# Pacing and placement of the background index-score job among the K, V and Q projections

A Trainium2 kernel in Tile, reviewed for correctness before it was run.

## The reference

~~~python
import math
import jax, jax.numpy as jnp
from jax import lax
import numpy as np
D_MODEL = 2048
BATCH = 1
SEQ = 256
DEPTH = 1
SSM_WIDTH = D_MODEL // 2
SSM_GROUP_CH = 16
SSM_GROUPS = SSM_WIDTH // SSM_GROUP_CH
SSM_STATE = 64
N_HEADS = 8
HEAD_DIM = 128
N_KV_HEADS = 2
GQA_GROUP = N_HEADS // N_KV_HEADS
ATTN_WIDTH = N_HEADS * HEAD_DIM
KV_WIDTH = N_KV_HEADS * HEAD_DIM
MIX_WIDTH = SSM_WIDTH + ATTN_WIDTH
N_IDX_HEADS = 16
IDX_DIM = 64
INDEX_TOPK = 256
Q_BLOCK = 128
D_FF = 5632
CONV_WIDTH = 3
LN_EPS = 1e-5
DEEPNORM_ALPHA = (2.0 * DEPTH) ** 0.25
DEEPNORM_BETA = (8.0 * DEPTH) ** -0.25
IN_SPLITS = (SSM_WIDTH, ATTN_WIDTH, KV_WIDTH, KV_WIDTH, N_IDX_HEADS * IDX_DIM, IDX_DIM, N_IDX_HEADS)
N_IN = sum(IN_SPLITS)
kernel_name = "hymba_s5_dsa_alibi_convffn_deepnorm"
def _layer_norm(x, g, b):
    xf = x.astype(jnp.float32)
    mu = jnp.mean(xf, axis=-1, keepdims=True)
    xc = xf - mu
    var = jnp.mean(xc * xc, axis=-1, keepdims=True)
    y = xc * lax.rsqrt(var + LN_EPS) * g.astype(jnp.float32) + b.astype(jnp.float32)
    return y.astype(x.dtype)
def _complex_linear_combine(left, right):
    a1r, a1i, b1r, b1i = left
    a2r, a2i, b2r, b2i = right
    ar = a2r * a1r - a2i * a1i
    ai = a2r * a1i + a2i * a1r
    br = a2r * b1r - a2i * b1i + b2r
    bi = a2r * b1i + a2i * b1r + b2i
    return (ar, ai, br, bi)
def _s5_mixer(u, a_re, a_im, log_dt, b_re, b_im, c_re, c_im, d, w_glu, b_glu):
    bsz, seq, _ = u.shape
    f32 = jnp.float32
    uf = u.astype(f32).reshape(bsz, seq, SSM_GROUPS, SSM_GROUP_CH)
    a_re = a_re.astype(f32)
    a_im = a_im.astype(f32)
    dt = jnp.exp(log_dt.astype(f32))[:, None]
    mag = jnp.exp(dt * a_re)
    ang = dt * a_im
    abar_re = mag * jnp.cos(ang)
    abar_im = mag * jnp.sin(ang)
    num_re = abar_re - 1.0
    num_im = abar_im
    den = a_re * a_re + a_im * a_im
    f_re = (num_re * a_re + num_im * a_im) / den
    f_im = (num_im * a_re - num_re * a_im) / den
    b_re = b_re.astype(f32)
    b_im = b_im.astype(f32)
    bbar_re = f_re[..., None] * b_re - f_im[..., None] * b_im
    bbar_im = f_re[..., None] * b_im + f_im[..., None] * b_re
    bu_re = jnp.einsum('bsgh,gph->bsgp', uf, bbar_re)
    bu_im = jnp.einsum('bsgh,gph->bsgp', uf, bbar_im)
    a_full_re = jnp.broadcast_to(abar_re, bu_re.shape)
    a_full_im = jnp.broadcast_to(abar_im, bu_re.shape)
    _, _, h_re, h_im = lax.associative_scan(
        _complex_linear_combine, (a_full_re, a_full_im, bu_re, bu_im), axis=1)
    y = (jnp.einsum('bsgp,ghp->bsgh', h_re, c_re.astype(f32))
         - jnp.einsum('bsgp,ghp->bsgh', h_im, c_im.astype(f32))
         + d.astype(f32) * uf)
    y = jax.nn.gelu(y.reshape(bsz, seq, SSM_WIDTH), approximate=False).astype(u.dtype)
    return y * jax.nn.sigmoid(y @ w_glu + b_glu)
def _alibi_slopes():
    h = jnp.arange(1, N_HEADS + 1, dtype=jnp.float32)
    return jnp.exp2(-8.0 * h / N_HEADS)
def _dsa_attention(q, k, v, q_idx, k_idx, w_idx):
    bsz, seq = q.shape[0], q.shape[1]
    n_keep = min(INDEX_TOPK, seq // 4)
    n_blocks = seq // Q_BLOCK
    slopes = _alibi_slopes().reshape(N_KV_HEADS, GQA_GROUP)
    key_pos = jnp.arange(seq, dtype=jnp.int32)
    scale = HEAD_DIM ** -0.5
    def to_blocks(a):
        return a.reshape(bsz, n_blocks, Q_BLOCK, *a.shape[2:]).swapaxes(0, 1)
    def block_fn(args):
        qb, qib, wb, blk = args
        t = blk * Q_BLOCK + jnp.arange(Q_BLOCK, dtype=jnp.int32)
        rel = jax.nn.relu(jnp.einsum('bqhd,bsd->bqhs', qib, k_idx))
        idx_score = jnp.einsum('bqh,bqhs->bqs', wb, rel).astype(jnp.float32)
        causal = key_pos[None, :] <= t[:, None]
        idx_score = jnp.where(causal[None], idx_score, -jnp.inf)
        _, sel = lax.top_k(idx_score, n_keep)
        valid = sel <= t[None, :, None]
        kg = jax.vmap(lambda kb, ib: kb[ib])(k, sel)
        vg = jax.vmap(lambda vb, ib: vb[ib])(v, sel)
        qg = qb.reshape(bsz, Q_BLOCK, N_KV_HEADS, GQA_GROUP, HEAD_DIM)
        logits = jnp.einsum('bqcgd,bqkcd->bqcgk', qg, kg).astype(jnp.float32) * scale
        dist = (t[None, :, None] - sel).astype(jnp.float32)
        logits = logits - slopes[None, None, :, :, None] * dist[:, :, None, None, :]
        logits = jnp.where(valid[:, :, None, None, :], logits, -jnp.inf)
        probs = jax.nn.softmax(logits, axis=-1).astype(vg.dtype)
        o = jnp.einsum('bqcgk,bqkcd->bqcgd', probs, vg)
        return o.reshape(bsz, Q_BLOCK, ATTN_WIDTH)
    out = lax.map(block_fn, (to_blocks(q), to_blocks(q_idx), to_blocks(w_idx),
                             jnp.arange(n_blocks, dtype=jnp.int32)))
    return out.swapaxes(0, 1).reshape(bsz, seq, ATTN_WIDTH)
def _conv_ffn(x, w_up, w_gate, conv_w, conv_b, w_down):
    seq = x.shape[1]
    h = x @ w_up
    hp = jnp.pad(h, ((0, 0), (CONV_WIDTH - 1, 0), (0, 0)))
    hc = conv_b + sum(conv_w[i] * hp[:, i:i + seq] for i in range(CONV_WIDTH))
    return (jax.nn.gelu(hc, approximate=False) * (x @ w_gate)) @ w_down
def setup_inputs(seed: int = 0) -> dict:
    key = jax.random.key(seed)
    ks = jax.random.split(key, 24)
    f32 = jnp.float32
    L = DEPTH
    def nrm(k, shape, scale):
        return jax.random.normal(k, shape, f32) * scale
    n = jnp.arange(SSM_STATE, dtype=f32)
    G, P, HG = SSM_GROUPS, SSM_STATE, SSM_GROUP_CH
    return {
        "x": nrm(ks[0], (BATCH, SEQ, D_MODEL), 1.0),
        "w_in": nrm(ks[1], (L, D_MODEL, N_IN), D_MODEL ** -0.5),
        "ssm_a_re": -0.5 * jnp.exp(nrm(ks[2], (L, G, P), 0.02)),
        "ssm_a_im": math.pi * n + nrm(ks[3], (L, G, P), 0.02),
        "ssm_log_dt": jax.random.uniform(ks[4], (L, G), f32, math.log(1e-3), math.log(1e-1)),
        "ssm_b_re": nrm(ks[5], (L, G, P, HG), (2.0 * HG) ** -0.5),
        "ssm_b_im": nrm(ks[6], (L, G, P, HG), (2.0 * HG) ** -0.5),
        "ssm_c_re": nrm(ks[7], (L, G, HG, P), P ** -0.5),
        "ssm_c_im": nrm(ks[8], (L, G, HG, P), P ** -0.5),
        "ssm_d": nrm(ks[9], (L, G, HG), 1.0),
        "w_glu": nrm(ks[10], (L, SSM_WIDTH, SSM_WIDTH), SSM_WIDTH ** -0.5),
        "b_glu": nrm(ks[11], (L, SSM_WIDTH), 0.01),
        "w_out": nrm(ks[12], (L, MIX_WIDTH, D_MODEL), MIX_WIDTH ** -0.5 * DEEPNORM_BETA),
        "ln1_g": 1.0 + nrm(ks[13], (L, D_MODEL), 0.02),
        "ln1_b": nrm(ks[14], (L, D_MODEL), 0.02),
        "w_up": nrm(ks[15], (L, D_MODEL, D_FF), D_MODEL ** -0.5),
        "w_gate": nrm(ks[16], (L, D_MODEL, D_FF), D_MODEL ** -0.5),
        "conv_w": nrm(ks[17], (L, CONV_WIDTH, D_FF), CONV_WIDTH ** -0.5),
        "conv_b": nrm(ks[18], (L, D_FF), 0.01),
        "w_down": nrm(ks[19], (L, D_FF, D_MODEL), D_FF ** -0.5 * DEEPNORM_BETA),
        "ln2_g": 1.0 + nrm(ks[20], (L, D_MODEL), 0.02),
        "ln2_b": nrm(ks[21], (L, D_MODEL), 0.02),
    }
def reference(x, w_in, ssm_a_re, ssm_a_im, ssm_log_dt, ssm_b_re, ssm_b_im, ssm_c_re,
              ssm_c_im, ssm_d, w_glu, b_glu, w_out, ln1_g, ln1_b, w_up, w_gate,
              conv_w, conv_b, w_down, ln2_g, ln2_b):
    bsz, seq, _ = x.shape
    split_at = [int(s) for s in np.cumsum(IN_SPLITS)[:-1]]
    idx_w_scale = (N_IDX_HEADS ** -0.5) * (IDX_DIM ** -0.5)
    h = x
    for l in range(DEPTH):
        proj = h @ w_in[l]
        u_ssm, q, k, v, qi, ki, wi = jnp.split(proj, split_at, axis=-1)
        q = q.reshape(bsz, seq, N_HEADS, HEAD_DIM)
        k = k.reshape(bsz, seq, N_KV_HEADS, HEAD_DIM)
        v = v.reshape(bsz, seq, N_KV_HEADS, HEAD_DIM)
        qi = qi.reshape(bsz, seq, N_IDX_HEADS, IDX_DIM)
        wi = wi * idx_w_scale
        y_ssm = _s5_mixer(u_ssm, ssm_a_re[l], ssm_a_im[l], ssm_log_dt[l], ssm_b_re[l],
                          ssm_b_im[l], ssm_c_re[l], ssm_c_im[l], ssm_d[l], w_glu[l], b_glu[l])
        y_attn = _dsa_attention(q, k, v, qi, ki, wi)
        mix = jnp.concatenate([y_ssm.astype(h.dtype), y_attn.astype(h.dtype)], axis=-1) @ w_out[l]
        h = _layer_norm(DEEPNORM_ALPHA * h + mix, ln1_g[l], ln1_b[l])
        f = _conv_ffn(h, w_up[l], w_gate[l], conv_w[l], conv_b[l], w_down[l])
        h = _layer_norm(DEEPNORM_ALPHA * h + f, ln2_g[l], ln2_b[l])
    return h
_drawn_inputs = setup_inputs
def setup_inputs(seed=0):
    import zlib
    import numpy as np
    out = dict(_drawn_inputs(seed))
    spreads = {}
    factors = {'ssm_a_re': 64.0,
     'ssm_a_im': 47.944,
     'ssm_log_dt': 50.008,
     'ssm_b_re': 64.0,
     'ssm_b_im': 64.0,
     'ssm_c_re': 64.0,
     'ssm_c_im': 64.0,
     'b_glu': 64.0,
     'conv_b': 8.0,
     'ln2_g': 8.271,
     'ln2_b': 7.952}
    for name, (base, spread) in spreads.items():
        noise = np.random.default_rng([zlib.crc32(name.encode()), seed]).standard_normal(out[name].shape)
        drawn = base * np.exp(spread * noise) if base else spread * noise
        out[name] = __import__('jax').numpy.asarray(drawn.astype(out[name].dtype))
    for name, factor in factors.items():
        out[name] = (out[name] * factor).astype(out[name].dtype)
    return out
~~~

## The kernel before

This version passed the check below.

Parts that the change does not touch are left out, as marked.

~~~python
import math
from contextlib import ExitStack
import numpy as np
import concourse.bass as bass
import concourse.tile as tile
from concourse import mybir
from concourse._compat import with_exitstack
F32 = mybir.dt.float32
F32R = mybir.dt.float32r
I32 = mybir.dt.int32
AF = mybir.ActivationFunctionType
ALU = mybir.AluOpType
AX = mybir.AxisListType
PSUM = bass.MemoryType.PSUM
P = 128
S = 256
D = 2048
NF = 44
ALPHA = 2.0 ** 0.25
EPS = 1e-5
NEG = -1e30
OUT = -3e38
MAGIC = 1.5 * 2.0 ** 23
N_KEEP = 64
SCALE = 128.0 ** -0.5
WARM = 16
SSM_FROM = 6
LEAD = 5
LAG = 5
PACE = 4
BY_DMA = range(0)
PRM = {}
# ... lines 33 to 37 left out
NPRM = _o
CST = {}
# ... lines 40 to 44 left out
NCST = _o
CST_FIRST = CST["twice"][0]
# ... lines 47 to 67 left out
def block_kernel(ctx: ExitStack, tc: tile.TileContext, x_t, x_n, prm_d, cst_d, ssm_d, w_u_d, w_in_d, w_kw_d, w_v_d,
                 w_glu_d, w_out_d, w_up_d, w_gate4_d, w_gate_d, w_down_d, ln_d, out_d):
    nc = tc.nc
    V, A, G, T = nc.vector, nc.scalar, nc.gpsimd, nc.tensor
    def pool(name, bufs=1, **kw):
        return tc.tile_pool(name=name, bufs=bufs, **kw)
# ... lines 74 to 86 left out
    halves = [w_u_d[i] for i in range(12)]
    for n, src in enumerate(order):
        if n == 36:
            halves_before_spare = len(halves)
# ... lines 91 to 97 left out
    def load():
        src = halves[state["next"]]
        raw = wraw.tile([P, 1024], F32, name="raw")
        nc.sync.dma_start(out=raw[:, :src.shape[1]], in_=src)
        n = state["next"]
        raws.append((raw, src.shape[1], special.get(n), src if n in BY_DMA else None))
        state["next"] += 1
    def fetch():
        with tc.high_priority():
            if not raws:
                load()
            raw, w, own, src = raws.pop(0)
            h = own[0]() if own else wh.tile([P, 1024], F32R, name="wh")
            A.activation(h[:, :w], raw[:, :w], AF.Copy)
            l = own[1]() if own else wl.tile([P, 1024], F32R, name="wl")
            if src is None:
                last_wl[:] = [V.tensor_sub(l[:, :w], raw[:, :w], h[:, :w].bitcast(F32)).ins]
            else:
                A.activation(l[:, :w], raw[:, :w], AF.Copy, scale=-1.0)
                G.dma_start(out=l[:, :w], in_=src, accum_op=ALU.add)
        ready.append((h, l))
    def next_half():
        while len(ready) < state["ahead"] and state["next"] < len(halves):
            fetch()
        return ready.pop(0)
    background = []
    def add_bg(gen, every):
        background.append([gen, every, 0])
    def pump():
        for job in list(background):
# ... lines 128 to 138 left out
    tables = []
    def in_turn(*args, **kw):
        if tables:
            with tc.issue_after(tables[-1]):
                ins = A.activation(*args, **kw)
        else:
            ins = A.activation(*args, **kw)
        tables.append(ins.ins)
    def split(h, l, src):
        A.activation(h, src, AF.Copy)
        V.tensor_sub(l, src, h.bitcast(F32))
    def mm3(out, lh, rh, start, stop):
        T.matmul(out, lhsT=lh[0], rhs=rh[0], start=start, stop=False)
        T.matmul(out, lhsT=lh[1], rhs=rh[0], start=False, stop=False)
        return T.matmul(out, lhsT=lh[0], rhs=rh[1], start=False, stop=stop).ins
    def act_tiles(what):
        return [ahl.tile([P, 4, 2, S], F32R, name=f"{what}{j}", tag=f"hl{j}") for j in range(4)]
    def both_parts(tiles):
        return [(t[:, :, 0, :], t[:, :, 1, :]) for t in tiles]
    def wide_half(out, half, tiles, kh):
        def passes(low):
            for k in range(8):
                r = tiles[(kh * 8 + k) // 4][:, k % 4]
                yield low, half[low][:, k * P:(k + 1) * P], r[:, 0] if low else r
        steps = list(passes(1)) + list(passes(0)) if kh else list(passes(0)) + list(passes(1))
        for i, (low, w, r) in enumerate(steps):
            ins = T.matmul(out[:, 0] if low else out, lhsT=w, rhs=r, start=kh == 0 and i == 0, stop=kh == 1 and i == 15)
        return ins.ins
    def add_parts(t, hi, lo):
        A.activation(t, lo, AF.Copy)
        V.tensor_tensor(t, t, hi, op=ALU.add)
    def kt_of(tiles, kt):
        h, l = tiles[kt // 4]
        return h[:, kt % 4, :], l[:, kt % 4, :]
    prm = const.tile([P, NPRM], F32, name="prm")
    cst = const.tile([P, NCST], F32, name="cst")
    pre = ctx.enter_context(ExitStack())
    proj = pre.enter_context(pool("proj"))
    tmp = ExitStack()
    at = ctx.enter_context(pool("att", side="right"))
    st = tmp.enter_context(pool("ssmt", side="right"))
    x_tiles = act_tiles("x")
    xt = both_parts(x_tiles)
    raw_b = st.tile([P, 2, 512], F32, name="raw_b", tag="t3")
    raw_c = proj.tile([P, 2, 512], F32, name="raw_c", tag="kv")
    xraw = [proj.tile([P, 1024], F32, name=f"xraw{j}", tag=("qi0", "qi1", "q0", "q1")[j]) for j in range(4)]
    def load_x(j, c=slice(0, 1024)):
        with tc.high_priority():
            nc.sync.dma_start(out=xraw[j][:, c], in_=x_t[:, j * 1024 + c.start:j * 1024 + c.stop])
            h, l = (t[:, c.start // S:c.stop // S] for t in xt[j])
            split(h, l, xraw[j][:, c].rearrange("p (a b) -> p a b", b=S))
    def load_some(t, src, lo, hi):
        nc.sync.dma_start(out=t[:, lo:hi], in_=src[:, lo:hi])
    first_loads = ExitStack()
    first_loads.enter_context(tc.manual_schedule(engines={mybir.EngineType.SP}))
    pieces = [slice(0, 512), slice(512, 1024)]
    def by_pieces(n):
        with tc.high_priority():
            raw, h, l = wraw.tile([P, 1024], F32, name="raw"), wh.tile([P, 1024], F32R, name="wh"), wl.tile([P, 1024], F32R, name="wl")
        ready.append((h, l))
        for c in pieces:
            yield
            with tc.high_priority():
                load_some(raw, halves[n], c.start, c.stop)
                split(h[:, c], l[:, c], raw[:, c])
# ... lines 204 to 209 left out
        load_x(0, c)
        next(first_halves[0], None)
    for g in first_halves[1:]:
        for _ in pieces:
            next(g, None)
    load_some(prm, prm_d, PRM["d"][0], NPRM)
    for c in pieces:
        load_x(1, c)
    fetch()
    load()
    load_x(2)
    load()
    load_x(3)
    load()
    def pc(name, i=None):
        o, w = PRM[name]
        return prm[:, o:o + w] if i is None else prm[:, o + i:o + i + 1]
    def cc(name, i=None):
        o, w = CST[name]
        return cst[:, o:o + w] if i is None else cst[:, o + i:o + i + 1]
    ident = cc("ident")
    ps = pre.enter_context(pool("ps", space=PSUM))
    def acc_tile():
        return ps.tile([P, 512], F32, name="acc", bufs=2)
    def misc_tile():
        return ps.tile([P, 512], F32, name="misc", bufs=2)
    pb = ExitStack()
    psb = pb.enter_context(pool("psb", space=PSUM))
    warm = st.tile([P, 1024], mybir.dt.bfloat16, name="warm", tag="ustk")[:, :512]
    V.memset(warm, 1.0)
    wp = misc_tile()
    for _ in range(WARM):
        T.matmul(wp, lhsT=warm[:, :P], rhs=warm, start=True, stop=True)
    def ws_tile(evac, m=P):
        acc = acc_tile()[:m, :S]
        for kt in range(16):
            if kt % 8 == 0:
                half = next_half()
            c = (kt % 8) * m
            mm3(acc, (half[0][:, c:c + m], half[1][:, c:c + m]), kt_of(xt, kt), kt == 0, kt == 15)
            pump()
        with tc.high_priority():
            return evac(acc)
    evacs = []
    def proj_tile(name, t=None):
        if t is None:
            t = proj.tile([P, S], F32, name=name)
        evacs.append(ws_tile(lambda acc: A.activation(t, acc[:, :S], AF.Copy)).ins)
        return t
    def proj_four(name):
        t = proj.tile([P, 4, S], F32, name=name)
        return [proj_tile(name, t[:, i]) for i in range(4)]
    ut, yt, hs = [], [], {}
    def u_tile(ct, acc):
        t = proj.tile([P, 2, P], F32, name=f"u{ct}")
        A.activation(t.rearrange("p two k -> p k two"), acc.rearrange("p (k two) -> p k two", two=2), AF.Copy)
        ut.append(t)
    bu = psb.tile([P, 2, 2, 512], F32, name="bu")
    accs = [a[:, :S] for a in [acc_tile(), acc_tile()] + [bu[:, i, j] for i in range(2) for j in range(2)]]
    for n in range(12):
        q, pair = divmod(n, 3)
        half = next_half()
        if n == 5:
            load_some(cst, cst_d, 0, CST_FIRST)
            load_some(raw_b.rearrange("p a b -> p (a b)"), ssm_d[:, :1024], 0, 1024)
        if n == 7:
            load_some(raw_c.rearrange("p a b -> p (a b)"), ssm_d[:, 1024:], 0, 1024)
            load_some(cst, cst_d, CST_FIRST, NCST)
        for t in range(2):
            for k in range(4):
                c = slice((4 * t + k) * P, (4 * t + k + 1) * P)
                mm3(accs[2 * pair + t], (half[0][:, c], half[1][:, c]), kt_of(xt, 4 * q + k), q == 0 and k == 0, q == 3 and k == 3)
        if q == 3:
            with tc.high_priority():
                for t in range(2):
                    u_tile(2 * pair + t, accs[2 * pair + t])
    first_loads.close()
    sc = ExitStack()
    ssmc = sc.enter_context(pool("ssmc"))
    bt = ssmc.tile([P, 8, 2, 2, P], F32, name="bt")
    cbd = [ssmc.tile([P, 32, 32], F32, name=f"cbd{i}") for i in range(4)]
    dfull = ssmc.tile([P, 8, 4, 32], F32, name="dfull")
    f2 = ssmc.tile([P, 32], F32, name="f2")
    r2 = ssmc.tile([P, 32], F32, name="r2")
    tab = [ssmc.tile([P, 2, 512], F32, name=n) for n in ("cos0", "sin0")]
    def by_pair(out, a, bi, row):
        for s_ in range(2):
            for ch in range(4):
                i = bi * 8 + ch * 2 + s_
                ins = A.activation(out[:, s_, ch * 128:(ch + 1) * 128], row, AF.Copy, scale=a[:, i:i + 1])
        return ins.ins
    def angles(bi, c, s):
        by_pair(c, f2, bi, cc("iota"))
        V.tensor_scalar(s, c, MAGIC, MAGIC, op0=ALU.add, op1=ALU.subtract)
        V.tensor_tensor(c, c, s, op=ALU.subtract)
        in_turn(s, c, AF.Sin, scale=2.0 * math.pi)
        A.activation(c, c, AF.Abs)
        in_turn(c, c, AF.Sin, scale=-2.0 * math.pi, bias=cc("halfpi"))
        return tables[-1]
    small = [at.tile([P, w // 32, 32], F32, name=f"small{i}", tag=t, bufs=n)
             for t, w, n in (("rel", 512, 2), ("score", S, 2), ("kbdl", 512, 1)) for i in range(n)]
    small = [t[:, i] for t in small for i in range(t.shape[1])]
    def t32(dt=F32):
# ... lines 313 to 329 left out
    def round_of(a, k):
        y = ts(a, k, ALU.mult)
        return ts(y, MAGIC, ALU.add, MAGIC, ALU.subtract, y)
    def exp_parts(a):
        a = ts(a, 88.0, ALU.min, -100.0, ALU.max)
# ... lines 335 to 361 left out
    sh = t32()
    in_turn(sh, tha, AF.Sin, scale=0.5)
    den = tt(tt(a_re, a_re, ALU.mult), tt(a_im, a_im, ALU.mult), ALU.add)
    rd = t32()
# ... lines 366 to 375 left out
    fr = tt(tt(tt(nr, a_re, ALU.mult), tt(ni, a_im, ALU.mult), ALU.add), rd, ALU.mult)
    fi = tt(tt(tt(ni, a_re, ALU.mult), tt(nr, a_im, ALU.mult), ALU.subtract), rd, ALU.mult)
    frs = tt(fr, sg, ALU.mult)
    fis = tt(fi, sg, ALU.mult)
# ... lines 380 to 385 left out
    for what, u_, v_ in (("b", st.tile([P, 2, 32, 16], F32, name="uvB", tag="t5"), st.tile([P, 2, 32, 16], F32, name="oB", tag="t1a")),
                         ("c", proj.tile([P, 2, 32, 16], F32, name="uvC", tag="q0"), proj.tile([P, 2, 32, 16], F32, name="oC", tag="q1"))):
# ... lines 388 to 399 left out
    def blockdiag(dst, src):
        for g in range(2):
            ins = A.activation(dst[:, :, g * 16:g * 16 + 16], src, AF.Copy, scale=cc("mg", g))
        return ins.ins
    bbd = [st.tile([P, 32, 2, 32], F32, name=f"bbd{i}", tag=("cs", "t12b")[i]) for i in range(2)]
    bA = cmul("b", fr, b_re, fi, b_im, ALU.subtract)
    blockdiag(bbd[0][:, :, 0, :], bA)
    bB = cmul("b", frs, b_im, fis, b_re, ALU.add)
    blockdiag(bbd[1][:, :, 0, :], bB)
    bC = cmul("b", ar, bA, ai, bB, ALU.subtract, b_re)
    blockdiag(bbd[0][:, :, 1, :], bC)
    bD = cmul("b", ar, bB, ai, bA, ALU.add, b_im)
    last_b = blockdiag(bbd[1][:, :, 1, :], bD)
    with tc.issue_after(last_b):
        last_angle = angles(0, *tab)
    for ct in range(8):
        tp = misc_tile()
        for h in range(2):
            for ri in range(2):
                k = (h * 2 + ri) * P
                pr = ct * 4 + h * 2
                T.transpose(tp[:, k:k + P], bbd[ri][:, pr:pr + 2].rearrange("p a b c -> p (a b c)"), ident)
        A.activation(bt[:, ct].rearrange("p a b c -> p (a b c)"), tp, AF.Copy)
    def direct():
        with tc.issue_after(last_wl[0]):
            V.tensor_tensor(cn, c_im, bc(nsg), op=ALU.mult)
            own = [(cbd[0], c_re), (cbd[1], cn), (cbd[2], cmul("c", ar, c_re, ai, cn, ALU.add)),
                   (cbd[3], cmul("c", ar, cn, ai, c_re, ALU.subtract))]
        for dst, src in own:
            with tc.issue_after(last_angle):
                blockdiag(dst, src)
            yield
        dp = misc_tile()
        for ct in range(8):
            for q in range(4):
                o = dp[32 * q:32 * q + 32, ct * 32:ct * 32 + 32]
                pr = ct * 4 + q
                T.matmul(o, lhsT=bbd[0][:, pr, 0, :], rhs=cbd[0][:, pr, :], start=True, stop=False)
                T.matmul(o, lhsT=bbd[1][:, pr, 0, :], rhs=cbd[1][:, pr, :], start=False, stop=True)
            yield
        dm = proj.tile([P, 8, 32], F32, name="dm", tag="kw")
        V.tensor_tensor(dm, cc("m32").unsqueeze(1).broadcast_to([P, 8, 32]),
                        pc("d").unsqueeze(2).broadcast_to([P, 8, 32]), op=ALU.mult)
        V.tensor_tensor(dm, dm, dp[:, :256].rearrange("p (a b) -> p a b", b=32), op=ALU.add)
        for q in range(4):
            A.activation(dfull[:, :, q, :], dm, AF.Copy, scale=cc("mq", q))
    def ssm_in(bi):
        ustk = st.tile([P, 2, 2, P], F32, name="ustk")
        for c in range(2):
            for h in range(2):
                for sd in range(2):
                    q = 2 * h + sd
                    for e in range(2):
                        r = 64 * sd + 32 * e
                        nc.sync.dma_start(out=ustk[r:r + 32, c, h, :], in_=ut[2 * bi + c][32 * q:32 * q + 32, 1 - e, :])
        def t4(name):
            return st.tile([P, 2, 512], F32, name=name)
        if bi == 0:
            c, s = tab
        else:
            cs = st.tile([P, 2, 2, 512], F32, name="cs")
            c, s = cs[:, 0], cs[:, 1]
            angles(bi, c, s)
        dec = t4("dec")
        with tc.issue_after(last_angle):
            by_pair(dec, r2, bi, cc("after0"))
        yield
        bu = psb.tile([P, 2, 2, 512], F32, name="bu")
        for c_ in range(2):
            for h in range(2):
                k = (c_ * 2 + h) * 128
                for sd in range(2):
                    r = slice(64 * sd, 64 * sd + 64)
                    for ri in range(2):
                        T.matmul(bu[:, sd, ri, k:k + 128], lhsT=bt[r, 2 * bi + c_, h, ri, :], rhs=ustk[r, c_, h, :],
                                 start=True, stop=True)
                        yield
        bre, bim = bu[:, :, 0, :], bu[:, :, 1, :]
        t3, t5 = t4("t3"), t4("t5")
        if bi % 2 == 0:
            t1, t2 = t4("t1a"), t4("t2a")
        else:
            t12 = st.tile([P, 2, 2, 512], F32, name="t12b")
# ... lines 483 to 487 left out
        V.tensor_tensor(t1, t1, t2, op=ALU.add)
        V.tensor_tensor(t3, t3, t5, op=ALU.subtract)
        fl = lambda t: t.rearrange("p q k -> p (q k)")
        V.tensor_tensor_scan(fl(t2), fl(dec), fl(t1), initial=0.0, op0=ALU.mult, op1=ALU.add)
        V.tensor_tensor_scan(fl(t5), fl(dec), fl(t3), initial=0.0, op0=ALU.mult, op1=ALU.add)
        V.tensor_tensor(t1, t2, c, op=ALU.mult)
        V.tensor_tensor(t3, t5, s, op=ALU.mult)
        V.tensor_tensor(t1, t1, t3, op=ALU.subtract)
        V.tensor_tensor(t2, t2, s, op=ALU.mult)
        V.tensor_tensor(t5, t5, c, op=ALU.mult)
        V.tensor_tensor(t2, t2, t5, op=ALU.add)
        hs[bi] = (t1, t2)
        yield
    def ssm_out(bi):
        hv = hs[bi]
        yp = misc_tile().rearrange("p (c e k) -> p c e k", c=2, e=2)
        for c_ in range(2):
            ct = 2 * bi + c_
            dd = st.tile([P, P], F32, name="dd")
            with tc.issue_after(last_angle):
                A.activation(dd, ident, AF.Copy, scale=pc("d", ct))
            for e in (1, 0):
                lead = dd if e else dfull[:, ct].rearrange("p a b -> p (a b)")
                T.matmul(yp[:, c_, e, :], lhsT=lead, rhs=ut[ct][:, e, :], start=True, stop=False)
                yield
                k1 = 1 - e
                for ri in range(2):
                    for q in range(4):
                        k = (c_ * 2 + q // 2) * 128
                        T.matmul(yp[32 * q:32 * q + 32, c_, e, k1:], lhsT=cbd[k1 * 2 + ri][:, ct * 4 + q, :],
                                 rhs=hv[ri][:, q % 2, k:k + 128 - k1], start=False, stop=ri == 1)
                    yield
        for c_ in range(2):
            y = proj.tile([P, S], F32, name=f"y{2 * bi + c_}", tag=f"u{2 * bi + c_}")
            A.activation(y.rearrange("p (k e) -> p e k", e=2), yp[:, c_], AF.Copy)
            yt.append(y)
        yield
    def ssm():
        yield from ssm_in(0)
        yield from direct()
        for bi in range(4):
            for _ in range(PACE):
                yield
            if bi < 3:
                yield from ssm_in(bi + 1)
            for _ in range(PACE):
                yield
            yield from ssm_out(bi)
    ssm_job = ssm()
    for ct in range(6, 8):
        if ct == SSM_FROM:
            add_bg(ssm_job, 1)
        ws_tile(lambda acc: u_tile(ct, acc))
    def index_four(name, low_tag):
        parts = [proj.tile([P, 4, S], F32R, name=name + n, tag=tag) for n, tag in (("h", name), ("l", low_tag))]
        tiles = [(parts[0][:, i], parts[1][:, i]) for i in range(4)]
        for h, l in tiles:
            ws_tile(lambda acc: split(h, l, acc[:, :S]))
        return tiles
    qit = index_four("qi0", "qi0l") + index_four("qi1", "q1")
    kw = proj.tile([P, S], F32, name="kw")[0:80]
    ws_tile(lambda acc: A.activation(kw, acc, AF.Copy), m=80)
    kbd = []
    wi = [proj.tile([P, 16], F32, name=f"wi{b}") for b in range(2)]
    nm = []
    def indexer():
        kp = misc_tile()
        T.matmul(kp[:, :S], lhsT=cc("twice")[0:64, :], rhs=kw[0:64, :], start=True, stop=True)
        kbd.append(st.tile([P, 2, S], F32R, name="kbdh", tag="ustk"))
        kbd.append(at.tile([P, 2, S], F32R, name="kbdl"))
        for e in range(2):
            own = cc("mg")[:, e:e + 1]
            A.activation(kbd[0][:, e], kp[:, :S], AF.Copy, scale=own)
            V.scalar_tensor_tensor(kbd[1][:, e], kp[:, :S], own, kbd[0][:, e].bitcast(F32), op0=ALU.mult, op1=ALU.subtract)
        kp = misc_tile()
        for b in range(2):
            T.transpose(kp[:, b * 128:b * 128 + 80], kw[:, b * 128:(b + 1) * 128], ident[0:80, 0:80])
        for b in range(2):
            A.activation(wi[b], kp[:, b * 128 + 64:b * 128 + 80], AF.Copy, scale=1.0 / 32.0)
        yield
        banks = psb.tile([P, 2, 2, 512], F32, name="ibanks", tag="bu")
        for b in range(2):
            w = 128 * (b + 1)
            score = at.tile([P, S], F32, name="score", bufs=2)
            for g in range(4):
                rel = []
                for hp in (2 * g, 2 * g + 1):
                    bank = banks[:, hp // 2 % 2, hp % 2]
                    out = bank[:, :2 * w].rearrange("p (e s) -> p e s", e=2)
                    (qh, ql), (kh, kl) = (t[:, b * 128:(b + 1) * 128] for t in qit[hp]), (t[:, :, 0:w] for t in kbd)
                    T.matmul(out, lhsT=qh, rhs=kh, start=True, stop=False)
                    T.matmul(out, lhsT=ql, rhs=kh, start=False, stop=False)
                    yield
                    T.matmul(out, lhsT=qh, rhs=kl, start=False, stop=True)
                    yield
                    t = at.tile([P, 512], F32, name="rel", bufs=2)
                    A.activation(t[:, :2 * w], bank[:, :2 * w], AF.Relu)
                    rel.append(t)
                for hp in (2 * g, 2 * g + 1):
                    for e in range(2):
                        hd = 2 * hp + e
                        V.scalar_tensor_tensor(score[:, :w], rel[hp % 2][:, e * w:(e + 1) * w],
                                               wi[b][:, hd:hd + 1], cc("cm")[:, S - w:] if hd == 0 else score[:, :w],
                                               op0=ALU.mult, op1=ALU.add)
            m8 = at.tile([P, 8], F32, name="m8", bufs=2)
            for r in range(N_KEEP // 8):
                V.max(m8, score[:, :w])
                V.match_replace(score[:, :w], m8, score[:, :w], OUT)
            V.tensor_scalar(score[:, :w], score[:, :w], OUT * 0.5, NEG, op0=ALU.is_gt, op1=ALU.mult)
            V.tensor_tensor(score[:, :w], score[:, :w], cc("nd")[:, S - w:], op=ALU.add)
            nm.append(score)
    index_job = indexer()
    add_bg(index_job, 1)
    kv = proj.tile([P, 4, S], F32, name="kv")
    kt_ = [proj_tile(f"k{c}", kv[:, c]) for c in range(2)]
    vt = [kv[:, 2 + b] for b in range(2)]
    accs = [acc_tile() for _ in range(2)]
    for n in range(4):
        half = next_half()
        for kt, b in [(kt, b) for kt in range(4) for b in range(2)] if n < 3 else [(kt, b) for b in range(2) for kt in range(4)]:
            c = kt * S
            xh, xl = kt_of(xt, 4 * n + kt)
            tk = slice(b * 128, (b + 1) * 128)
            mm3(accs[b][:, :S], (xh[:, tk], xl[:, tk]), (half[0][:, c:c + S], half[1][:, c:c + S]), n + kt == 0, n + kt == 6)
            pump()
            if n + kt == 6:
                with tc.high_priority():
                    A.activation(vt[b], accs[b][:, :S], AF.Copy)
    qt = proj_four("q0")
    drain(ssm_job)
    sc.close()
    post = pre.enter_context(pool("post"))
    class Attend:
        def __init__(self, c, b):
            self.c, self.b, self.w = c, b, 128 * (b + 1)
        def scores(self):
            c, b, w = self.c, self.b, self.w
            self.e4 = e4 = post.tile([P, 4, w], F32, name=f"e4{b}", bufs=2)
            self.mx = mx = post.tile([P, 4], F32, name="mx", bufs=4)
            nh = 512 // w
            for g0 in range(0, 4, nh):
                lp = misc_tile()
                for g in range(g0, g0 + nh):
                    T.matmul(lp[:, (g - g0) * w:(g - g0 + 1) * w], lhsT=qt[4 * c + g][:, b * 128:(b + 1) * 128],
                             rhs=kt_[c][:, 0:w], start=True, stop=True)
                for g in range(g0, g0 + nh):
                    hd = c * 4 + g
                    V.scalar_tensor_tensor(e4[:, g], lp[:, (g - g0) * w:(g - g0 + 1) * w], SCALE * 2.0 ** (hd + 1),
                                           nm[b][:, :w], op0=ALU.mult, op1=ALU.add)
            V.tensor_reduce(mx, e4, axis=AX.X, op=ALU.max)
            V.tensor_tensor(mx, mx, cc("nslope")[:, c * 4:c * 4 + 4], op=ALU.mult)
        def weights(self):
            e4 = self.e4
            sm = post.tile([P, 4], F32, name="sm", bufs=2)
            for g in range(4):
                in_turn(e4[:, g], e4[:, g], AF.Exp, scale=2.0 ** -(self.c * 4 + g + 1), bias=self.mx[:, g:g + 1],
                        accum_out=sm[:, g:g + 1])
            rs = post.tile([P, 4], F32, name="rs", bufs=2)
            V.reciprocal(rs, sm)
            for g in range(4):
                V.tensor_scalar(e4[:, g], e4[:, g], rs[:, g:g + 1], None, op0=ALU.mult)
        def turn(self):
            self.pt = []
            for sb in range(self.b + 1):
                tp = misc_tile()
                for g in range(4):
                    T.transpose(tp[:, g * 128:(g + 1) * 128], self.e4[:, g, sb * 128:(sb + 1) * 128], ident)
                t = post.tile([P, 512], F32, name="pt", bufs=3)
                A.activation(t, tp, AF.Copy)
                self.pt.append(t)
        def values(self):
            c, b = self.c, self.b
            op = misc_tile()
            for sb in range(b + 1):
                T.matmul(op, lhsT=vt[sb][:, c * 128:(c + 1) * 128], rhs=self.pt[sb], start=sb == 0, stop=sb == b)
            tk = slice(b * 128, (b + 1) * 128)
            h, l = mix[2 + c]
            split(h[:, :, tk], l[:, :, tk], op.rearrange("p (a b) -> p a b", a=4))
    a00, a10, a01, a11 = (Attend(c, b) for b in range(2) for c in range(2))
    yh4 = [st.tile([P, 4, S], F32R, name=f"yh{i}", tag=("t1a", "t2a")[i]) for i in range(2)]
    yl4 = [st.tile([P, 4, S], F32R, name=f"yl{i}", tag=("t3", "t5")[i]) for i in range(2)]
    yh, yl = ([t[i // 4][:, i % 4] for i in range(8)] for t in (yh4, yl4))
    mix = [None, None, (post.tile([P, 4, S], F32R, name="mixh"), post.tile([P, 4, S], F32R, name="mixl")), None]
    def glu_in():
        for i in range(8):
            with tc.issue_after(evacs[-1]):
                in_turn(yt[i], yt[i], AF.Gelu)
            split(yh[i], yl[i], yt[i])
            yield
    add_bg(glu_in(), 1)
    qt += proj_four("q1")
    drain()
# ... lines 680 to 683 left out
    mix = [hl[0], hl[1], mix[2], hl[3]]
    def glu_products(acc, half, kts):
        for kt in kts:
            mm3(acc[:, :S], (half[0][:, kt * P:(kt + 1) * P], half[1][:, kt * P:(kt + 1) * P]), (yh[kt], yl[kt]),
                kt == 0, kt == 7)
    def glu_acc(nt):
        return pso.tile([P, 512], F32, name="glu", tag=("o00", "o01", "o10", "o11")[nt % 4])
    first_glu = [(glu_acc(nt), next_half()) for nt in range(2)]
    for some in (range(6), range(6, 8)):
        for acc, half in first_glu:
            glu_products(acc, half, some)
    for nt in range(8):
        h, l = mix[nt // 4]
        if nt < 2:
            acc = first_glu[nt][0]
        else:
            acc = glu_acc(nt)
            glu_products(acc, next_half(), range(8))
        sgm = post.tile([P, S], F32, name="sgm", bufs=2)
        in_turn(sgm, acc[:, :S], AF.Sigmoid, bias=pc("bglu", nt))
        V.tensor_tensor(sgm, sgm, yt[nt], op=ALU.mult)
        split(h[:, nt % 4, :], l[:, nt % 4, :], sgm)
# ... lines 706 to 711 left out
    z = zp.tile([P, 2, D], F32, name="z")
    nc.sync.dma_start(out=z, in_=x_n)
    def root_ready(pl):
        t = pl.tile([P, 1], F32, name="root")
        in_turn(t, cc("eps"), AF.Sqrt)
    def mean_of(pl, stats_b):
        mv = pl.tile([P, 2], F32, name="mv", bufs=2)
        V.bn_aggr(mv, stats_b)
        ve = pl.tile([P, 1], F32, name="ve", bufs=2)
        V.tensor_scalar(ve, mv[:, 1:2], EPS, None, op0=ALU.add)
        return mv[:, 0:1], ve
    def root_of(pl, ve):
        sq = pl.tile([P, 1], F32, name="sq", bufs=2)
        in_turn(sq, ve, AF.Sqrt)
        return sq
    def rstd_steps(pl, ve, sq):
        y = pl.tile([P, 1], F32, name="yr", bufs=2)
        V.reciprocal(y, sq)
        yield y
        q = pl.tile([P, 1], F32, name="qr", bufs=2)
        V.scalar_tensor_tensor(q, y, ve, y, op0=ALU.mult, op1=ALU.mult)
        yield y
        V.tensor_scalar(q, q, -0.5, 1.5, op0=ALU.mult, op1=ALU.add)
        yield y
        V.tensor_tensor(y, y, q, op=ALU.mult)
        yield y
    def rstd_of(pl, ve, sq):
        return list(rstd_steps(pl, ve, sq))[-1]
# ... lines 740 to 742 left out
    stats = post.tile([P, 2, 4, 6], F32, name="stats")
    def residual(b, db, acc):
        zs = z[:, b, db * 512:(db + 1) * 512]
        V.scalar_tensor_tensor(zs, zs, ALPHA, acc, op0=ALU.mult, op1=ALU.add)
        V.bn_stats(stats[:, b, db, :], zs)
    class Norm1:
# ... lines 749 to 754 left out
        def centre(self):
            zs = self.cols(0)
            V.scalar_tensor_tensor(zs, zs, self.mean, ln10[:, 0], op0=ALU.subtract, op1=ALU.mult)
        def root(self):
            self.sq = root_of(post, self.ve)
        def scale(self, js):
            for j in js:
                zs = self.cols(j)
# ... lines 763 to 765 left out
                else:
                    V.tensor_scalar(zs, zs, self.mean, self.rstd, op0=ALU.subtract, op1=ALU.mult)
        def turn(self, j):
            self.tp[j] = misc_tile()
            for k in range(4):
                T.transpose(self.tp[j][:, k * 128:(k + 1) * 128], self.cols(j)[:, k * 128:(k + 1) * 128], ident)
        def parts(self, j):
            src = self.tp.pop(j).rearrange("p (a b) -> p a b", a=4)
            if j:
                t = post.tile([P, 4, 128], F32, name="h1f", tag="pt", bufs=3)
                for k in range(4):
                    A.activation(t[:, k], src[:, k], AF.Identity, scale=pc("g1", 4 * j + k), bias=pc("b1", 4 * j + k))
                src = t
            tk = slice(self.b * 128, (self.b + 1) * 128)
            h, l = hl[j]
            split(h[:, :, tk], l[:, :, tk], src)
    def spare(i):
        if i % 11 < 5:
            return lambda: wxh.tile([P, 1024], F32R, name="wxh"), lambda: wxl.tile([P, 1024], F32R, name="wxl")
        n = i % 11 - 5
        return (lambda: proj.tile([P, 1024], F32R, name="wqh", tag=("qi0", "q0")[n]),
                lambda: proj.tile([P, 1024], F32R, name="wql", tag=("qi1", "q1")[n]))
    first = halves_before_spare
    for i in range(22):
        if i % 11 < 7:
            special[first + i] = spare(i)
    def rows_half(out, tiles, kt0, half, b, n):
        tk = slice(b * 128, (b + 1) * 128)
        for k in range(2):
            kt = kt0 + k
# ... lines 796 to 799 left out
    def row_banks(i):
        return [pso.tile([P, 512], F32, name=f"o{i}{b}") for b in range(2)]
# ... lines 802 to 807 left out
    with tc.manual_schedule(engines={mybir.EngineType.PE}):
        for some in (range(4), range(4, 6), range(6, 8)):
            if 6 in some:
                root_ready(post)
                ln10 = proj.tile([P, 2, 512], F32, name="ln10", tag="kv")
# ... lines 813 to 889 left out
    gate4 = [at.tile([P, 512], F32, name="gate4", tag="rel", bufs=2) for _ in range(2)]
# ... lines 891 to 899 left out
    act = ff.tile([P, NF, S], F32, name="act")
    ln_t = {}
    def load_ln(which):
        for i, n in enumerate(("g", "b")):
            ln_t[n] = lnp.tile([P, D], F32, name=f"ln{n}")
            nc.sync.dma_start(out=ln_t[n], in_=ln_d[which * 2 + i:which * 2 + i + 1, :].broadcast_to([P, D]))
    with pool("pd", space=PSUM) as pd:
        for f in range(NF):
            pu = []
            for which in range(1 if f < 4 else 2):
                p = pd.tile([P, 2, S], F32, name=f"pd{which}", bufs=2)
                for kh in range(2):
                    last = wide_half(p, next_half(), h1t, kh)
                t = ff.tile([P, S], F32, name=f"sum{which}", bufs=2)
                add_parts(t, p[:, 0], p[:, 1])
                pu.append(t)
            if f < 4:
                if f % 2 == 0:
                    gt = pe0.tile([P, 2, S], F32, name="gt", tag=f"e0{f // 2}")
# ... lines 919 to 922 left out
            hc = ff.tile([P, S], F32, name="hc", bufs=2)
# ... lines 924 to 940 left out
    accs = [[pool_.tile([P, 512], F32, name=f"e{b}{db}") for db in range(4)] for b, pool_ in enumerate((pe0, pe1))]
    def spare2(i):
        if i < 2:
            room = []
            def high():
                room.append(ahl.tile([P, 2, 1024], F32R, name="wx", tag=f"hl{i + 2}"))
                return room[0][:, 0]
            return high, lambda: room.pop()[:, 1]
        return lambda: wx2.tile([P, 1024], F32R, name=f"wxh{i}"), lambda: wx2.tile([P, 1024], F32R, name=f"wxl{i}")
# ... lines 950 to 953 left out
    def act_split(f):
        if f < 1:
            h, l = (ff.tile([P, S], F32R, name=f"act{n}{f}") for n in "hl")
        else:
            slot, place = (f - 1) // 4, (f - 1) % 4
            if place == 0:
                parts[slot] = ahl.tile([P, 4, 2, S], F32R, name="acthl", tag=f"hl{slot % 2}")
            h, l = (parts[slot][:, place, i] for i in range(2))
        split(h, l, act[:, f, :])
        return h, l
    def down(f, b, db, hl, half):
        tk = slice(b * 128, (b + 1) * 128)
        w = slice((db % 2) * 512, (db % 2) * 512 + 512)
        mm3(accs[b][db], (hl[0][:, tk], hl[1][:, tk]), (half[0][:, w], half[1][:, w]), f == 0,
            f == (NF - 1 if (b, db) != (1, 3) else NF - LAG - 1))
    stats = ff.tile([P, 2, 8, 6], F32, name="stats2")
    root_ready(ff)
    def residual2(b, db, whole=True):
        zs = z[:, b, db * 512:(db + 1) * 512]
        V.scalar_tensor_tensor(zs, zs, ALPHA, accs[b][db], op0=ALU.mult, op1=ALU.add)
# ... lines 974 to 995 left out
    def ln2_last(b):
# ... lines 997 to 1010 left out
        diag = ff.tile([P, P], F32, name="diag")
# ... lines 1012 to 1103 left out
def kernel(**inputs):
# ... lines 1105 to 1108 left out
    for name, a in _layout(inputs).items():
        arrays[f"in_{name}_dram"] = a
        args.append(nc.dram_tensor(f"in_{name}_dram", a.shape, mybir.dt.from_np(a.dtype), kind="ExternalInput").ap())
    args.append(nc.dram_tensor("out_0_dram", (S, D), F32, kind="ExternalOutput").ap())
# ... lines 1113 to 1117 left out
~~~

## The change

The indexer's setup (the doubled key product, the transposed head weights and their evacuation) moves out of the generator to just after the first K projection. It goes through one accumulator bank into an SBUF copy `kps`, so the setup no longer uses the `misc` banks. The index-score products are then spread thinly over the remaining projections, one step every five pumps. Each product is pinned behind the projection matmul just issued, so that it fills gaps on the tensor engine without delaying the projections. The V projection's first half is reordered so that its second accumulator is needed later.

~~~diff
--- before.py
+++ after.py
@@ -239,15 +239,16 @@
     V.memset(warm, 1.0)
     wp = misc_tile()
     for _ in range(WARM):
         T.matmul(wp, lhsT=warm[:, :P], rhs=warm, start=True, stop=True)
+    last_mm = []
     def ws_tile(evac, m=P):
         acc = acc_tile()[:m, :S]
         for kt in range(16):
             if kt % 8 == 0:
                 half = next_half()
             c = (kt % 8) * m
-            mm3(acc, (half[0][:, c:c + m], half[1][:, c:c + m]), kt_of(xt, kt), kt == 0, kt == 15)
+            last_mm[:] = [mm3(acc, (half[0][:, c:c + m], half[1][:, c:c + m]), kt_of(xt, kt), kt == 0, kt == 15)]
             pump()
         with tc.high_priority():
             return evac(acc)
     evacs = []
@@ -550,21 +551,14 @@
     kbd = []
     wi = [proj.tile([P, 16], F32, name=f"wi{b}") for b in range(2)]
     nm = []
     def indexer():
-        kp = misc_tile()
-        T.matmul(kp[:, :S], lhsT=cc("twice")[0:64, :], rhs=kw[0:64, :], start=True, stop=True)
-        kbd.append(st.tile([P, 2, S], F32R, name="kbdh", tag="ustk"))
-        kbd.append(at.tile([P, 2, S], F32R, name="kbdl"))
         for e in range(2):
             own = cc("mg")[:, e:e + 1]
-            A.activation(kbd[0][:, e], kp[:, :S], AF.Copy, scale=own)
-            V.scalar_tensor_tensor(kbd[1][:, e], kp[:, :S], own, kbd[0][:, e].bitcast(F32), op0=ALU.mult, op1=ALU.subtract)
-        kp = misc_tile()
+            A.activation(kbd[0][:, e], kps[:, :S], AF.Copy, scale=own)
+            V.scalar_tensor_tensor(kbd[1][:, e], kps[:, :S], own, kbd[0][:, e].bitcast(F32), op0=ALU.mult, op1=ALU.subtract)
         for b in range(2):
-            T.transpose(kp[:, b * 128:b * 128 + 80], kw[:, b * 128:(b + 1) * 128], ident[0:80, 0:80])
-        for b in range(2):
-            A.activation(wi[b], kp[:, b * 128 + 64:b * 128 + 80], AF.Copy, scale=1.0 / 32.0)
+            A.activation(wi[b], kps[:, S + b * 128 + 64:S + b * 128 + 80], AF.Copy, scale=1.0 / 32.0)
         yield
         banks = psb.tile([P, 2, 2, 512], F32, name="ibanks", tag="bu")
         for b in range(2):
             w = 128 * (b + 1)
@@ -574,13 +568,13 @@
                 for hp in (2 * g, 2 * g + 1):
                     bank = banks[:, hp // 2 % 2, hp % 2]
                     out = bank[:, :2 * w].rearrange("p (e s) -> p e s", e=2)
                     (qh, ql), (kh, kl) = (t[:, b * 128:(b + 1) * 128] for t in qit[hp]), (t[:, :, 0:w] for t in kbd)
-                    T.matmul(out, lhsT=qh, rhs=kh, start=True, stop=False)
-                    T.matmul(out, lhsT=ql, rhs=kh, start=False, stop=False)
-                    yield
-                    T.matmul(out, lhsT=qh, rhs=kl, start=False, stop=True)
-                    yield
+                    for i, (q, k) in enumerate(((qh, kh), (ql, kh), (qh, kl))):
+                        with tc.issue_after(last_mm[0]):
+                            T.matmul(out, lhsT=q, rhs=k, start=i == 0, stop=i == 2)
+                        if i:
+                            yield
                     t = at.tile([P, 512], F32, name="rel", bufs=2)
                     A.activation(t[:, :2 * w], bank[:, :2 * w], AF.Relu)
                     rel.append(t)
                 for hp in (2 * g, 2 * g + 1):
@@ -595,23 +589,37 @@
                 V.match_replace(score[:, :w], m8, score[:, :w], OUT)
             V.tensor_scalar(score[:, :w], score[:, :w], OUT * 0.5, NEG, op0=ALU.is_gt, op1=ALU.mult)
             V.tensor_tensor(score[:, :w], score[:, :w], cc("nd")[:, S - w:], op=ALU.add)
             nm.append(score)
+    kv = proj.tile([P, 4, S], F32, name="kv")
+    kt_ = [proj_tile("k0", kv[:, 0])]
+    kp = acc_tile()
+    T.matmul(kp[:, :S], lhsT=cc("twice")[0:64, :], rhs=kw[0:64, :], start=True, stop=True)
+    for b in range(2):
+        T.transpose(kp[:, S + b * 128:S + b * 128 + 80], kw[:, b * 128:(b + 1) * 128], ident[0:80, 0:80])
+    kps = at.tile([P, 512], F32, name="kps", tag="rel", bufs=2)
+    with tc.high_priority():
+        A.activation(kps[:, :S], kp[:, :S], AF.Copy)
+        for b in range(2):
+            bs = slice(S + b * 128, S + b * 128 + 80)
+            A.activation(kps[:, bs], kp[:, bs], AF.Copy)
+    kbd.append(st.tile([P, 2, S], F32R, name="kbdh", tag="ustk"))
+    kbd.append(at.tile([P, 2, S], F32R, name="kbdl"))
     index_job = indexer()
-    add_bg(index_job, 1)
-    kv = proj.tile([P, 4, S], F32, name="kv")
-    kt_ = [proj_tile(f"k{c}", kv[:, c]) for c in range(2)]
+    add_bg(index_job, 5)
+    kt_ += [proj_tile("k1", kv[:, 1])]
     vt = [kv[:, 2 + b] for b in range(2)]
     accs = [acc_tile() for _ in range(2)]
     for n in range(4):
         half = next_half()
-        for kt, b in [(kt, b) for kt in range(4) for b in range(2)] if n < 3 else [(kt, b) for b in range(2) for kt in range(4)]:
+        for kt, b in [(kt, b) for kt in range(4) for b in range(2)] if 0 < n < 3 else [(kt, b) for b in range(2) for kt in range(4)]:
             c = kt * S
             xh, xl = kt_of(xt, 4 * n + kt)
             tk = slice(b * 128, (b + 1) * 128)
-            mm3(accs[b][:, :S], (xh[:, tk], xl[:, tk]), (half[0][:, c:c + S], half[1][:, c:c + S]), n + kt == 0, n + kt == 6)
+            last_mm[:] = [mm3(accs[b][:, :S], (xh[:, tk], xl[:, tk]), (half[0][:, c:c + S], half[1][:, c:c + S]),
+                              4 * n + kt == 0, 4 * n + kt == 15)]
             pump()
-            if n + kt == 6:
+            if 4 * n + kt == 15:
                 with tc.high_priority():
                     A.activation(vt[b], accs[b][:, :S], AF.Copy)
     qt = proj_four("q0")
     drain(ssm_job)
~~~

## The check

The check is the build for the chip, then a run in the instruction-level simulator with its race detector on. The run must end, and the outputs must be finite and agree with the reference within bounds. The ways it can end:

A. it passes
B. a data race: two accesses to the same memory (SBUF, PSUM or DRAM) that nothing orders, a PSUM bank conflict among them
C. a semaphore race: a wait that different increments can meet, or an increment or clear that is not ordered with a wait and can change what the wait sees
D. deadlock or hang: instructions wait on each other for ever, whether the build finds the cycle, the simulator stops, or the run times out
E. NaN or inf turns up in an output or on the way
F. wrong values: finite, but they differ from the reference by more than the check allows
G. a read of memory that was never written or still holds another tile's data, or an access out of bounds
H. the build refuses the kernel: no space, an operand or instruction that the hardware rules do not allow, or a check of the builder such as low-precision accumulation
I. the chip stops the program with an error

## The review, before the run

**Arithmetic and flags.** `n + kt == 0` and `n + kt == 6` held only at (0,0) and (3,3). `4 * n + kt == 0` and `== 15` select the same trips. The per-accumulator `kt` order is unchanged, so the V sums are unchanged. The index group keeps one `start` and one `stop` over the same three products. `kps` is an fp32 copy, so `kbd` and `wi` get the same values.

**`kp` in one bank.** The matmul writes columns 0–255, and the transposes write 256–335 and 384–463. Nothing accumulates across them. The copies read exactly those columns, and `wi` reads 320–335 and 448–463, all written. Safe.

**`kps` in tag `rel`, two slots.** The `small` tiles that held them are last used in `direct()`. The SSM job needs 168 yields (18 + 12 + 3×39 + 21) and gets 176 pumps by the end of `kw`, so it is finished. `kps` is read only in the first index step. `kbdh` in `ustk` is clear for the same reason.

**`acc`, two slots.** The order is k0, kp, k1, accs[0], accs[1]. Running `b` outermost at n = 0 matches that order. Safe in itself.

**`last_mm`.** `mm3` returns `.ins`, and in `ws_tile` and the V loop the list is set before every `pump()`. The `with` closes before each `yield`. Safe as code.

**The slower cadence against slot reuse.** This deserves the least trust. `index_four("qi1", "q1")` puts the low parts of `qit[4..7]` in proj tag `q1`, and `pool("proj")` has `bufs=1`. Later `qt += proj_four("q1")` writes a tile of that same tag. It cannot take the slot until every reader of the low parts has finished, which means the index products with `lhsT=ql` for hp 4–7, for both b.

Before the change, the job needed 34 calls at one per pump from k0. It ended two pumps into V, long before `q1`.

Now it starts at k1 with `add_bg(index_job, 5)`. The body of `pump` is not shown; the count takes `every` at its name.
- Pumps are 16 (k1) + 32 (V) + 64 (q0) = 112 before `q1`, then 16 for each q1 tile.
- Calls fall on pumps 5, 10, and so on. Call 1 is setup, calls 2–17 are b = 0, and calls 18–33 are b = 1 with two calls per hp.
- By pump 112 only 22 calls have run. `drain(ssm_job)` appears to name only the finished SSM job, so it does not help.
- For b = 1, hp 4 is at pumps 130 and 135, hp 5 at 140 and 145, hp 6 at 150 and 155, hp 7 at 160 and 165.
- q1 tile 0 spans pumps 113–128, tile 1 129–144, tile 2 145–160, tile 3 161–176.

The first evacuation into `q1` is therefore traced at pump 128, while hp 4–7 of b = 1 still have to read the old occupant.

If those products were free to move, they could run early and release the slot. `with tc.issue_after(last_mm[0])` forbids that. hp 5's last product, at pump 145, must follow a matmul of q1 tile 2, and the later ones follow tiles 2 and 3.

Tile 2 needs an `acc` slot. Both are held by q1 tiles 0 and 1, whose evacuations write `q1`. The cycle is:
1. The tile 0 evacuation waits for the `q1` slot.
2. The slot waits for the index products of hp 5–7.
3. Those products wait for the tile 2 matmuls.
4. The tile 2 matmuls wait for the tile 0 evacuation.

A one-phase shift in the pump counter (calls at 1, 6, and so on) still leaves hp 6 and hp 7 behind tile 2. `tc.high_priority()` on the evacuation does not create a slot.

**Other ends.** `nm` is complete after `drain()`, and no `scores()` call is visible earlier. `ibanks` has the `bu` tag to itself once the SSM job is done. No new pool or tag takes space.

Chances: A 5, B 1, C 1, D 88, E 0, F 1, G 2, H 2, I 0.

Forecast: D

## The result

The version deadlocked.

~~~text
DeadlockException: Deadlock detected!
Tile ln10_3723 (needed by I-3724, InstDMACopy from kernel.py::822) is waiting for a slot of tag 'kv' of pool 'proj' (bufs=1); all of that tag's slots are held by kv_1972.
Tile q1_2590 (needed by I-2682, InstActivation from kernel.py::258) is waiting for a slot of tag 'q1' (without tag= or offset=, a tile's tag is its name) of pool 'proj' (bufs=1); all of that tag's slots are held by qi1l_1449.
Tile acc_2758 (needed by I-2765, InstMatmult from kernel.py::151) is waiting for a slot of tag 'acc' (without tag= or offset=, a tile's tag is its name) of pool 'ps' (bufs=2); all of that tag's slots are held by acc_2591, acc_2683.
Tile wh_2800 (needed by I-2801, InstActivation from kernel.py::111) is waiting for a slot of tag 'wh' (without tag= or offset=, a tile's tag is its name) of pool 'wh' (bufs=4); all of that tag's slots are held by wh_2653, wh_2686, wh_2725, wh_2761.
Tile raw_2931 (needed by I-2932, InstDMACopy from kernel.py::101) is waiting for a slot of tag 'raw' (without tag= or offset=, a tile's tag is its name) of pool 'wraw' (bufs=3); all of that tag's slots are held by raw_2798, raw_2835, raw_2866.
If the tiles on a line above must be live at the same time, raise bufs= for their tag or give some of them another tag.
  line 1121, in kernel: with tile.TileContext(nc, schedule_with_timeline_sim=True) as tc:
~~~

## The repair

A later version passed the same check. Against the failing version:

~~~diff
--- before.py
+++ after.py
@@ -251,20 +251,20 @@
             pump()
         with tc.high_priority():
             return evac(acc)
     evacs = []
     def proj_tile(name, t=None):
         if t is None:
             t = proj.tile([P, S], F32, name=name)
         evacs.append(ws_tile(lambda acc: A.activation(t, acc[:, :S], AF.Copy)).ins)
         return t
-    def proj_four(name):
-        t = proj.tile([P, 4, S], F32, name=name)
+    def proj_four(name, where=proj):
+        t = where.tile([P, 4, S], F32, name=name)
         return [proj_tile(name, t[:, i]) for i in range(4)]
     ut, yt, hs = [], [], {}
     def u_tile(ct, acc):
         t = proj.tile([P, 2, P], F32, name=f"u{ct}")
         A.activation(t.rearrange("p two k -> p k two"), acc.rearrange("p (k two) -> p k two", two=2), AF.Copy)
         ut.append(t)
     bu = psb.tile([P, 2, 2, 512], F32, name="bu")
     accs = [a[:, :S] for a in [acc_tile(), acc_tile()] + [bu[:, i, j] for i in range(2) for j in range(2)]]
     for n in range(12):
@@ -596,22 +596,24 @@
     T.matmul(kp[:, :S], lhsT=cc("twice")[0:64, :], rhs=kw[0:64, :], start=True, stop=True)
     for b in range(2):
         T.transpose(kp[:, S + b * 128:S + b * 128 + 80], kw[:, b * 128:(b + 1) * 128], ident[0:80, 0:80])
     kps = at.tile([P, 512], F32, name="kps", tag="rel", bufs=2)
     with tc.high_priority():
         A.activation(kps[:, :S], kp[:, :S], AF.Copy)
         for b in range(2):
             bs = slice(S + b * 128, S + b * 128 + 80)
             A.activation(kps[:, bs], kp[:, bs], AF.Copy)
+    while 3 not in hs:
+        next(ssm_job)
     kbd.append(st.tile([P, 2, S], F32R, name="kbdh", tag="ustk"))
     kbd.append(at.tile([P, 2, S], F32R, name="kbdl"))
     index_job = indexer()
-    add_bg(index_job, 5)
+    add_bg(index_job, 4)
     kt_ += [proj_tile("k1", kv[:, 1])]
     vt = [kv[:, 2 + b] for b in range(2)]
     accs = [acc_tile() for _ in range(2)]
     for n in range(4):
         half = next_half()
         for kt, b in [(kt, b) for kt in range(4) for b in range(2)] if 0 < n < 3 else [(kt, b) for b in range(2) for kt in range(4)]:
             c = kt * S
             xh, xl = kt_of(xt, 4 * n + kt)
             tk = slice(b * 128, (b + 1) * 128)
@@ -677,19 +679,19 @@
     yh, yl = ([t[i // 4][:, i % 4] for i in range(8)] for t in (yh4, yl4))
     mix = [None, None, (post.tile([P, 4, S], F32R, name="mixh"), post.tile([P, 4, S], F32R, name="mixl")), None]
     def glu_in():
         for i in range(8):
             with tc.issue_after(evacs[-1]):
                 in_turn(yt[i], yt[i], AF.Gelu)
             split(yh[i], yl[i], yt[i])
             yield
     add_bg(glu_in(), 1)
-    qt += proj_four("q1")
+    qt += proj_four("q1", post)
     drain()
     pb.close()
     pso = pre.enter_context(pool("pso", space=PSUM))
     hl_tiles = act_tiles("mix")
     hl = both_parts(hl_tiles)
     mix = [hl[0], hl[1], mix[2], hl[3]]
     def glu_products(acc, half, kts):
         for kt in kts:
             mm3(acc[:, :S], (half[0][:, kt * P:(kt + 1) * P], half[1][:, kt * P:(kt + 1) * P]), (yh[kt], yl[kt]),
@@ -741,19 +743,19 @@
         yield y
         V.tensor_scalar(q, q, -0.5, 1.5, op0=ALU.mult, op1=ALU.add)
         yield y
         V.tensor_tensor(y, y, q, op=ALU.mult)
         yield y
     def rstd_of(pl, ve, sq):
         return list(rstd_steps(pl, ve, sq))[-1]
     more = ExitStack()
     wxh = more.enter_context(pool("wxh", 5))
-    wxl = more.enter_context(pool("wxl", 5))
+    wxl = more.enter_context(pool("wxl", 4))
     stats = post.tile([P, 2, 4, 6], F32, name="stats")
     def residual(b, db, acc):
         zs = z[:, b, db * 512:(db + 1) * 512]
         V.scalar_tensor_tensor(zs, zs, ALPHA, acc, op0=ALU.mult, op1=ALU.add)
         V.bn_stats(stats[:, b, db, :], zs)
     class Norm1:
         def __init__(self, b):
             self.b, self.tp = b, {}
         def cols(self, j):
@@ -782,19 +784,21 @@
             if j:
                 t = post.tile([P, 4, 128], F32, name="h1f", tag="pt", bufs=3)
                 for k in range(4):
                     A.activation(t[:, k], src[:, k], AF.Identity, scale=pc("g1", 4 * j + k), bias=pc("b1", 4 * j + k))
                 src = t
             tk = slice(self.b * 128, (self.b + 1) * 128)
             h, l = hl[j]
             split(h[:, :, tk], l[:, :, tk], src)
     def spare(i):
-        if i % 11 < 5:
+        if i % 11 == 4:
+            return lambda: wxh.tile([P, 1024], F32R, name="wxh"), lambda: proj.tile([P, 1024], F32R, name="wxl4", tag="qi0l")
+        if i % 11 < 4:
             return lambda: wxh.tile([P, 1024], F32R, name="wxh"), lambda: wxl.tile([P, 1024], F32R, name="wxl")
         n = i % 11 - 5
         return (lambda: proj.tile([P, 1024], F32R, name="wqh", tag=("qi0", "q0")[n]),
                 lambda: proj.tile([P, 1024], F32R, name="wql", tag=("qi1", "q1")[n]))
     first = halves_before_spare
     for i in range(22):
         if i % 11 < 7:
             special[first + i] = spare(i)
     def rows_half(out, tiles, kt0, half, b, n):
~~~

## Which parts matter

Each of these was run through the same check:

- only the part of the repair at lines 260 to 261 (from `def proj_four(name):`) of the failing version: deadlocked, as before
- only the part of the repair at lines 605 to 605 (from `kbd.append(st.tile([P, 2, S], F32R, name="kbdh", tag="ustk"))`) of the failing version: deadlocked, as before
- only the part of the repair at lines 608 to 608 (from `add_bg(index_job, 5)`) of the failing version: passed the check
- only the part of the repair at lines 750 to 750 (from `wxl = more.enter_context(pool("wxl", 5))`) of the failing version: deadlocked, as before
- only the part of the repair at lines 791 to 791 (from `if i % 11 < 5:`) of the failing version: deadlocked, as before

## Why

**The resource.** `index_four("qi1", "q1")` puts the tile named `qi1l` in tag `q1` of pool `proj`, which has one slot. It holds the low parts of `qit[4]` to `qit[7]`. Its readers are the `(ql, kh)` products for hp 4–7, at b = 0 and b = 1. Later `proj_four("q1")` creates another tile of that tag, first written by the evacuation of its first accumulator.

**Code order.** After `add_bg(index_job, 5)` come 16 pumps for k1, 32 for V and 64 for q0. The four q1 tiles then span pumps 113–128, 129–144, 145–160 and 161–176. If the job is called on pumps 5, 10 and so on, its b = 1 reads of `qi1l` are calls 26, 28, 30 and 32. Those are pumps 130, 140, 150 and 160. The waiter, the evacuation of q1 tile 0, is traced between pumps 128 and 129. The holder was created far earlier, but four of its reads are traced after the waiter.

**Why they cannot move up.** `with tc.issue_after(last_mm[0])` places each product behind the projection matmul just traced. The hp 4 and hp 5 reads sit behind q1 tile 1, which has an accumulator. The hp 6 and hp 7 reads sit behind q1 tile 2.

**The ring behind the message.** `acc_2591` directly follows `q1_2590`, so it is tile 0's accumulator. I-2682 directly precedes `acc_2683`, so I-2682 is tile 0's evacuation and `acc_2683` belongs to tile 1. `acc_2758` is tile 2's.
1. I-2682 waits for the slot held by `qi1l_1449`.
2. That slot waits for the hp 6 and hp 7 products.
3. Those products wait for tile 2 matmuls.
4. Tile 2 waits for an `acc` slot. Both are held by tiles whose evacuations write `q1_2590`.

The remaining lines read as consequences. The `wh` and `raw` stages back up behind stalled matmuls. `ln10` waits for the slot of `kv`, which the attention reads, and the c = 1 part of that attention needs q1; where the attention is called lies in lines left out.

**What removes it.** `add_bg(index_job, 4)` alone passed. Under the same count, the b = 1 reads move to pumps 104, 112, 120 and 128. All are traced before tile 0's evacuation, and none is behind a later tile. The cycle is gone, so this is a cure rather than a silenced check. It rests on the cadence: a read behind tile 2, at pump 145 or later, would close the ring again.

**The other parts.**
- The new `where=proj` parameter alone deadlocked. Its default leaves the placement unchanged.
- `while 3 not in hs:` alone deadlocked. By the review's count the SSM job has already finished there, so the loop does nothing.
- `wxl` with 4 buffers, and the changed `spare`, each alone deadlocked. They change uses of pools and tags that are traced after q1. They look like room made for a q1 tile in `post`.
- `qt += proj_four("q1", post)` was not run without the rest. Together with the new parameter it would take q1 out of the contested tag and should break the ring at cadence 5 as well. Whether `post` then fits without the `wxl` change was not run either.

**Not settled.** The body of `pump` is left out, so the phase of the counter is inferred. Calls on pumps 1, 6 and so on would put hp 6 and hp 7 at 146 and 156, still behind tile 2. The message does not print the `issue_after` edges. Dropping them at cadence 5 was not run.

## On a chip

No program reaches the chip, because the exception is raised while the schedule is built, at the `tile.TileContext` line in the message. If the same waits were emitted they could never be met, and the Trainium skill's "Debugging Trainium Hangs" lists an unsatisfiable set of dependencies among the causes of a hang; that case was not run.

## The review in hindsight

The review forecast D and named a cycle whose two slot waits the tool printed. The deciding step was to find that `qi1l` and the later q1 tile share tag `q1` with one slot. It then counted pumps to 112 and placed the job's calls against the four q1 tiles. It also checked that one shifted counter phase still leaves hp 6 and hp 7 behind tile 2, which covered one doubt about the unseen body of `pump`.

One detail is wrong. "hp 5's last product, at pump 145, must follow a matmul of q1 tile 2" is true of the order, but the review then puts hp 5 among the products that both hold the slot and wait for tile 2. That last product is `(qh, kl)`, and `qh` lies in tag `qi1`, not `q1`. Only the `(ql, kh)` product reads `qi1l`, and for hp 5 it falls at pump 140, behind tile 1. The loop `enumerate(((qh, kh), (ql, kh), (qh, kl)))` shows this. The ring closes on hp 6 and hp 7 alone, so the forecast is unaffected.

## What to carry to other kernels

When a background job is slowed down, recount where its last read of every shared tag falls against the first write of that tag's next tile. With one slot, a read traced after that write is tolerable only if the scheduler can still run it without work that waits on the write. An ordering edge such as `issue_after` can take that freedom away. Follow the edge to the matmul it names, then to that matmul's accumulator slot, and see whether that slot's release needs the same write.
